# A change to a kernel

A Trainium2 kernel in raw Bass. Each change is traced through the code before it is run; then its result is given, and at the end why.

## The inputs

From the reference program:

~~~python
D_MODEL = 1024
BATCH = 1
SEQ = 512
DEPTH = 2
PLE_DIM = 256
ROPE_THETA = 500000.0
MAX_POS_OFFSET = 4096
A_HEAD_DIM = 64
A_HEADS = D_MODEL // (2 * A_HEAD_DIM)
A_ROT = A_HEAD_DIM // 4
A_PATTERNS = ((128, 1), (512, 4), (2048, 16))
B_HEADS = D_MODEL // 128
B_Q_LORA = 3 * D_MODEL // 8
B_KV_LORA = D_MODEL // 4
B_NOPE = 64
B_ROPE = 32
B_V = 64
C_HEAD_DIM = 64
C_HEADS = D_MODEL // (2 * C_HEAD_DIM)
C_ROT = C_HEAD_DIM // 4
D_FF = 256 * math.ceil(8 * D_MODEL / 3 / 256)
CONV_WIDTH = 3
Q_BLOCK = 128
LN_EPS = 1e-5
RMS_EPS = 1e-6
NEG_INF = -1e30
N_AB = (DEPTH + 1) // 2
N_C = DEPTH // 2
ALPHA = (2 * DEPTH) ** 0.25
BETA = (8 * DEPTH) ** -0.25
A_WIDTH = A_HEADS * A_HEAD_DIM
AB_IN = 3 * A_WIDTH + B_Q_LORA + B_KV_LORA + B_ROPE
AB_MIX = A_WIDTH + B_HEADS * B_V
C_QK = C_HEADS * 2 * C_HEAD_DIM
C_MIX = C_HEADS * 2 * C_HEAD_DIM
N_BRANCH = 4
BRANCH_WIDTH = D_MODEL // N_BRANCH
HEAD_DIM = 64
NSA_HEADS = BRANCH_WIDTH // HEAD_DIM
NSA_CMP_LEN = 32
def setup_inputs(seed=0):
    out = dict(first_inputs(seed))
    for name, value in second_inputs(seed + 1).items():
        if name != "x":
            out[name + "_2"] = value
    return out
def setup_inputs(seed=0):
    import zlib
    import numpy as np
    out = dict(_drawn_inputs(seed))
    spreads = {}
    factors = {'ab_q_norm': 8.0,
     'ab_kv_norm': 8.0,
     'c_subln': 8.0,
     'ffn_conv_b': 7.645,
     'cmp_pos_2': 5.358,
     'cmp_b1_2': 21.996,
     'cmp_b2_2': 8.0}
    for name, (base, spread) in spreads.items():
        noise = np.random.default_rng([zlib.crc32(name.encode()), seed]).standard_normal(out[name].shape)
        drawn = base * np.exp(spread * noise) if base else spread * noise
        out[name] = __import__('jax').numpy.asarray(drawn.astype(out[name].dtype))
    for name, factor in factors.items():
        out[name] = (out[name] * factor).astype(out[name].dtype)
    return out
~~~

## The kernel

This version passes the check below. Parts that the changes do not touch are left out, as marked.

~~~python
import math
from contextlib import ExitStack
import numpy as np
import concourse.bass as bass
from concourse import mybir
F32 = mybir.dt.float32
F32R = mybir.dt.float32r
BF16 = mybir.dt.bfloat16
I32 = mybir.dt.int32
ALU = mybir.AluOpType
ACT = mybir.ActivationFunctionType
AX_X = mybir.AxisListType.X
# ... lines 13 to 16 left out
ST = S // P
# ... lines 18 to 105 left out
        kind, at = key[0], key[1:]
# ... lines 107 to 296 left out
UNITS = attention_units()
TURNS = [(u, i) for u in UNITS for i in range(ST)]
TURN_AT = {key: n for n, key in enumerate(TURNS)}
GROUPS = list(dict.fromkeys(group_of(u) for u in UNITS))
GROUP_AT = {u: GROUPS.index(group_of(u)) for u in UNITS}
# ... lines 302 to 327 left out
def build(nc, dram, out):
    ctx = ExitStack()
    with ctx:
        def sb(name, shape, dt=F32):
            return ctx.enter_context(nc.sbuf_tensor(name, shape, dt))
        def sem(name):
            return ctx.enter_context(nc.semaphore(name))
# ... lines 335 to 357 left out
        rowsum = sb("rowsum", [P, 8])
        rownorm = sb("rownorm", [P, 8])
# ... lines 360 to 363 left out
        neg_lam = sb("neg_lam", [P, 8])
# ... lines 365 to 368 left out
        psum = [banks[:, i, :] for i in range(8)]
# ... lines 370 to 403 left out
        mix = place(48, KD, S)
        pos_raw, pos_f = mix[:, 0, :].bitcast(I32), mix[:, 1, :]
        lam_in = mix[:, 2, 0:4 * HD]
        masks_in = place(48 + 6, S + P)
        angle, turns, rest = z[:, 0:2, :], z[:, 2:4, :], z[:, 4:6, :]
        kpe = place(132, S)
        lat_square = z[:, 1:6, :]
        lat = mix[:, 3:8, :]
# ... lines 412 to 421 left out
        square = place(64, KD, S)
# ... lines 423 to 489 left out
        squared, summed, std_ready, normed = sem("squared"), sem("summed"), sem("std_ready"), sem("normed")
        scored, maxed, exped, scaled = sem("scored"), sem("maxed"), sem("exped"), sem("scaled")
        c_summed, c_upper_ready = sem("c_summed"), sem("c_upper_ready")
        second_upper, second_split = sem("second_upper"), sem("second_split")
        turned, pt_stored, weighed, attended = sem("turned"), sem("pt_stored"), sem("weighed"), sem("attended")
# ... lines 495 to 497 left out
        square_added, late_summed, variance = sem("square_added"), sem("late_summed"), sem("variance")
        x_joined = sem("x_joined")
        drift_turned = sem("drift_turned")
        drift_squared, drift_ready, recentered = sem("drift_squared"), sem("drift_ready"), sem("recentered")
        conv_mid, conv_done, gelu_done, hid_ready = (sem("conv_mid"), sem("conv_done"), sem("gelu_done"),
                                                     sem("hid_ready"))
        conv_mid2 = sem("conv_mid2")
        p_projected, p_kept = sem("p_projected"), sem("p_kept")
        p_loaded, ple_sig, ple_term, x_ple = sem("p_loaded"), sem("ple_sig"), sem("ple_term"), sem("x_ple")
        kpe_spread = sem("kpe_spread")
        first_values = sem("first_values")
        inverted, p0_scaled = sem("inverted"), sem("p0_scaled")
        c_inverse, c_spread = sem("c_inverse"), sem("c_spread")
        constants_bf = sem("constants_bf")
        stored, prepared, spread = sem("stored"), sem("prepared"), sem("spread")
        compress_step, cleared, gated = sem("compress_step"), sem("cleared"), sem("gated")
        sig_ready, merged, merge_link, x_next = sem("sig_ready"), sem("merged"), sem("merge_link"), sem("x_next")
        out_stored = sem("out_stored")
        T = {}
        T["v"] = Tally([("A", i) for i in range(4)] + [("B", i) for i in range(4)] + [("C", i) for i in range(8)])
        T["squared"], T["summed"], T["std"], T["normed"] = Tally(), Tally(), Tally(), Tally()
        for n in range(5):
            T["squared"].add(("lat", n))
# ... lines 521 to 524 left out
        def plan_ln(i):
            for n in range(KD):
                T["squared"].add(("ln", i, n)), T["normed"].add(("ln", i, n))
# ... lines 528 to 538 left out
        for n in range(C_HEADS):
            T["squared"].add(("C", n)), T["normed"].add(("C", n))
# ... lines 541 to 543 left out
        for i in range(DEPTH + 1):
            for n in range(KD):
                T["squared"].add(("rms", i, n)), T["normed"].add(("rms", i, n))
            T["summed"].add(("rms", i)), T["std"].add(("rms", i))
        T["parts"] = Tally([("x", 0, n) for n in range(KD)] + [("lat", n) for n in range(5)])
        for layer in range(DEPTH):
            keys = [("mix", layer, n) for n in range(KD)] + [("p", layer)] + [("ln", 2 * layer, n) for n in range(KD)]
# ... lines 551 to 569 left out
        first_c = TURN_AT[("C", 0), 0]
# ... lines 571 to 580 left out
        def out_bank(u):
            return psum[6] if len(u) == 3 else psum[6 + GROUP_AT[u] % 2]
# ... lines 583 to 611 left out
        def _(pe):
# ... lines 613 to 699 left out
            def scores(u, i, q, k, extra, causal=False, in_parts=None):
                t = TURN_AT[(u, i)]
                if t >= 2:
                    pe.wait_ge(maxed if u[0] == "A" else exped, 2 * t - 2)
# ... lines 704 to 719 left out
            def heads_in_pairs(units, q, k, v, extra, causal=False, seed=None, between=None, last_rope=None,
                               second=None, opened=None, in_parts=None):
                turns = [(u, i) for u in units for i in range(ST)]
                halves = [(u, h) for u in units for h in range(2)]
                def values(u, h, tiles):
                    g = GROUP_AT[u]
                    opens = not seed or u[0] == "fox"
                    last = 2 * h + 1 if causal else ST - 1
                    for t in tiles:
                        if t == 0:
                            pe.wait_ge(pt_stored, TURN_AT[(u, 2 * h + 1)] + 1)
                            if h == 0 and seed and u[0] != "win":
                                pe.wait_ge(attended, g)
                                if u[0] == "slc":
                                    seed(u)
                            elif h == 0 and not seed and g >= 2:
                                pe.wait_ge(attended, g - 1)
                        lo = max(t * P - 2 * P * h, 0) if causal else 0
                        for c in range(2):
                            mm = pe.matmul(out_bank(u)[HD * c:HD * c + HD, 2 * P * h + lo:2 * P * h + 2 * P], v(u, t, c),
                                           pt_half[:, h, c, t, lo:2 * P], start=(opens and h == 0 and t == 0),
                                           stop=(t == last), skip_group_check=True)
                    if h == 1 and tiles[-1] == last and u[0] != "slc":
                        mm.then_inc(weighed, 1)
# ... lines 744 to 746 left out
                for u, i in turns[:AHEAD]:
# ... lines 748 to 757 left out
                for n, (u, i) in enumerate(turns):
                    if n + AHEAD < len(turns):
                        scores(*turns[n + AHEAD], q, k, extra, causal, in_parts)
                    t = TURN_AT[(u, i)]
# ... lines 762 to 776 left out
            def heads_blended(units, q, k, v, rhs, in_parts):
                turns = [(u, i) for u in units for i in range(ST)]
                def values(u, t):
                    g = GROUP_AT[u]
                    if t == 0:
                        pe.wait_ge(pt_stored, TURN_AT[(u, ST - 1)] + 1)
                        pe.wait_ge(attended, g - 1)
                    mm = pe.matmul(psum[6 + g % 2], v(u, t), pt_of(u)[:, t, :], start=(t == 0), stop=(t == ST - 1),
                                   skip_group_check=True)
                    if t == ST - 1:
                        mm.then_inc(weighed, 1)
                for u, i in turns[:ST - 1]:
# ... lines 789 to 795 left out
                for n, (u, i) in enumerate(turns):
                    if n + ST - 1 < len(turns):
                        scores(*turns[n + ST - 1], q, k, lambda u: [], in_parts=in_parts)
                    t = TURN_AT[(u, i)]
# ... lines 800 to 810 left out
                    if n >= ST:
                        values(turns[n - ST][0], i)
# ... lines 813 to 817 left out
            def residual_norm(i):
# ... lines 819 to 830 left out
                for n in range(SQUARES_ODD if i % 2 else KD - 1, KD):
                    pe.wait_ge(squared, T["squared"][("ln", i, n)])
# ... lines 833 to 835 left out
            def sum_squares(key, bank, count, tile, names=None):
                for n in range(count):
                    pe.wait_ge(squared, T["squared"][names(n) if names else key + (n,)])
# ... lines 839 to 964 left out
            def mixer_b():
                pe.wait_ge(parts_ready, T["parts"][("lat", 4)])
                for i in range(3):
                    w = arrived(("qup", i))
                    for c in range(2):
                        n = 2 * i + c
                        if n >= 4:
                            pe.wait_ge(attended, GROUP_AT[("A", n - 2)] + 1)
# ... lines 973 to 1004 left out
            def heads_ab(kind):
# ... lines 1006 to 1039 left out
                heads_in_pairs([u for u in UNITS if u[0] == kind], q, k, v, lambda u: [],
# ... lines 1041 to 1058 left out
            def heads_c():
# ... lines 1060 to 1065 left out
                heads_blended([u for u in UNITS if u[0] == "C"], lambda u, c: qk_c[half(c), u[1], :],
                              lambda u, c: qk_c[half(c), 8 + u[1], :], lambda u, t: v_c[:, t, u[1] * P:u[1] * P + P],
                              lambda k: both(moving_c, np.s_[:, k, :]), parts_c)
                for n in range(C_HEADS):
                    g, rows = n // 4, slice(32 * (n % 4), 32 * (n % 4) + 32)
                    pe.wait_ge(squared, T["squared"][("C", n)])
                    mm = pe.matmul(psum[g][rows, :], ones[:, 0:32], square[:, n, :], start=True, stop=True)
# ... lines 1073 to 1081 left out
            def sum_rms(i):
                pe.wait_ge(squares_summed, i + 1)
                mm = pe.matmul(psum[7][:], ones, early_sum, start=True, stop=False, skip_group_check=True)
                for n in range(EARLY_RMS[i], KD):
                    pe.wait_ge(squared, T["squared"][("rms", i, n)])
                    mm = pe.matmul(psum[7][:], ones, z[:, n, :], start=False, stop=(n == KD - 1), skip_group_check=True)
                mm.then_inc(summed, 1)
            def compress(layer, i):
# ... lines 1090 to 1092 left out
                for l in range(8):
# ... lines 1094 to 1096 left out
                    at, last = 8 * i + l, i == 3 and l == 7
                    pe.matmul(psum[3][:, 0:4 * CMP_N], w[0][:, l * P:l * P + P],
                              blocks[:, at].rearrange("p a c n -> p (a c n)"), start=(at == 0), stop=last,
                              skip_group_check=True)
                    mm = pe.matmul(psum[3][:, 0:2 * CMP_N], w[1][:, l * P:l * P + P],
                                   blocks[:, at, 0].rearrange("p c n -> p (c n)"), start=False, stop=last,
# ... lines 1103 to 1132 left out
            def project_second(layer):
# ... lines 1134 to 1181 left out
                def pool_products():
                    prepared_at("pooled")
                    for g in range(4):
                        rows = slice(HD * (g % 2), HD * (g % 2) + HD)
                        at = lo + 192 + HD * (g // 2)
                        pe.matmul(psum[4 + g][rows, :], small_w[rows, at:at + HD], mix[rows, 2 + g // 2, :], start=True,
# ... lines 1188 to 1191 left out
            def heads_second(layer):
# ... lines 1193 to 1199 left out
                def gate_third(n):
                    if n == len(turns) - 1:
# ... lines 1202 to 1218 left out
                turns = [(u, i) for u in UNITS if len(u) == 3 and u[1] == layer for i in range(ST)]
# ... lines 1220 to 1224 left out
                heads_in_pairs([u for u in UNITS if len(u) == 3 and u[1] == layer], None, None, v, extra, in_parts=parts_second, causal=True, seed=seed,
# ... lines 1226 to 1291 left out
        def _(act):
            linked = [0]
            def link(ins):
                linked[0] += 1
                ins.then_inc(link_act, 1)
                act.wait_ge(link_act, linked[0])
            def raw(job, dst, src, scale=1.0, bias=None):
                if bias is None:
                    ins = act.activation(dst, src, ACT.Copy, scale=scale)
# ... lines 1301 to 1303 left out
            def raw_upper(job, src, scale=1.0, late=False):
# ... lines 1305 to 1308 left out
                act.activation(hi, src, ACT.Copy, scale=scale).then_inc(rope_raw, 1)
            def upper(key, dst, src):
                act.activation(dst, src, ACT.Copy).then_inc(hi_ready, 1)
            def values(keys, blk, dst, src):
                act.wait_ge(block_done, done(blk))
                for i, _ in enumerate(keys):
                    act.activation(dst(i), src(i), ACT.Copy).then_inc(v_stored, 1)
# ... lines 1316 to 1318 left out
            def attention(units, causal=False, masked=False, between=None):
                turns = [(u, i) for u in units for i in range(ST)]
                def copy_turned(u, i):
                    t = TURN_AT[(u, i)]
                    act.wait_ge(turned, t + 1)
                    kt, lo = i + 1 if causal else ST, i % 2 * P
                    act.activation(pt_half[:, i // 2, :, 0:kt, lo:lo + P],
                                   banks[:, 4:6, 0:kt * P].rearrange("p c (k q) -> p c k q", k=kt),
                                   ACT.Copy).then_inc(pt_stored, 1)
                for n, (u, i) in enumerate(turns):
                    t = TURN_AT[(u, i)]
                    w = (i + 1) * P if causal else S
                    for c in range(2):
# ... lines 1332 to 1335 left out
                        act.activation(p, p if masked else psum[2 * (t % 2) + c][:, 0:w], ACT.Exp, bias=negmax[:, at:at + 1],
                                       scale=-1.0 if masked else 1.0, accum_out=rowsum[:, at:at + 1]).then_inc(exped, 1)
                    if between:
                        between(n)
                    if n:
                        copy_turned(*turns[n - 1])
                copy_turned(*turns[-1])
                if between:
                    between(len(turns))
            def attention_c(units):
                turns = [(u, i) for u in units for i in range(ST)]
                def copy_turned(u, i):
                    t, g = TURN_AT[(u, i)], GROUP_AT[u]
                    act.wait_ge(turned, t + 1)
                    if i == 0:
                        act.wait_ge(weighed, g - 1)
                    act.activation(pt_of(u)[:, :, i * P:i * P + P], psum[4 + t % 2].rearrange("p (k q) -> p k q", k=ST),
# ... lines 1353 to 1361 stand in the diff
                    act.wait_ge(turned, max(t - 2, first_c))
                    if n >= 3:
                        copy_turned(*turns[n - 3])
                    for c in range(2):
                        act.wait_ge(maxed, 2 * t + c + 1)
                        at = 2 * (t % 4) + c
                        act.activation(blend_slot(t, c), psum[2 * (t % 2) + c], ACT.Exp, bias=negmax[:, at:at + 1],
                                       accum_out=rowsum[:, at:at + 1]).then_inc(exped, 1)
# ... lines 1370 to 1372 left out
                    if i == 3 and n > 2 * ST:
                        finish(units[n // ST - 2])
                act.activation(table_in[:, 1:2], col("eps_ln"), ACT.Sqrt)
                for at in turns[-3:]:
                    copy_turned(*at)
                for u in units[-2:]:
                    finish(u)
# ... lines 1380 to 1382 left out
            def setup():
# ... lines 1384 to 1403 left out
                act.activation(neg_lam[:, 2:4], neg_lam[:, 0:2], ACT.Exp).then_inc(setup_act, 1)
            def mixer_a():
                act.wait_ge(constants_bf, 3)
                for n in range(5):
                    act.wait_ge(block_done, done(("lat", n)))
                    act.activation(lat[:, n, :], psum[n % 4][:], ACT.Copy).then_inc(lat_raw, 1)
                    act.wait_ge(lat_raw, n + 1)
                    act.activation(lat_square[:, n, :], lat[:, n, :], ACT.Square).then_inc(squared, 1)
# ... lines 1412 to 1419 left out
            def mixer_b():
# ... lines 1421 to 1423 left out
                for h in range(B_HEADS):
                    act.wait_ge(block_done, done(("qup", 1 + h // 4)))
                    bank = psum[2 + h // 2 if h < 4 else 4 + h // 2]
                    act.activation(q_b[0:B_NOPE, h, :], bank[HD * (h % 2):HD * (h % 2) + HD, :], ACT.Copy,
                                   scale=B_QK ** -0.5).then_inc(qb_stored, 1)
                act.wait_ge(block_done, done(("kvk", 0)))
                for h in range(B_HEADS):
                    act.activation(k_b[0:B_NOPE, h, :], psum[h // 2][HD * (h % 2):HD * (h % 2) + HD, :],
                                   ACT.Copy).then_inc(kb_stored, 1)
            def split_mix(layer, last, tiles):
                act.wait_ge(block_done, done(last))
                for n in tiles:
                    act.wait_ge(normed, T["normed"][("C", n)])
                    upper(("mix", layer, n), moving[0][:, n, :], mix[:, n, :])
            def scaled_ahead(i):
# ... lines 1439 to 1442 left out
                for n in range(direct(i), KD):
                    act.activation(tiles[:, n, :], x[:, n, :], ACT.Copy, scale=ALPHA).then_inc(prescaled, 1)
            def keep_first_p(layer, n):
# ... lines 1446 to 1449 left out
                act.activation(first_p[n], psum[FIRST_P_BANK[n]][:], ACT.Copy).then_inc(p_kept, 1)
            def norm_squares(i):
                src = z_ffn if i % 2 else z
                if i % 2 == 0:
                    act.wait_ge(p_loaded, 16 * (i // 2 + 1))
                    act.wait_ge(parts_ready, T["parts"][("mix", i // 2, KD - 1)])
# ... lines 1456 to 1458 left out
                for n in range(KD):
# ... lines 1460 to 1471 left out
                    act.activation(dst, src[:, n, :], ACT.Square).then_inc(squared, 1)
                act.wait_ge(mean_ready, i + 1)
                act.activation(drift, psum[5][:], ACT.Copy, scale=1.0 / D).then_inc(drift_ready, 1)
                act.activation(table_in[:, 1:2], col("eps_ln"), ACT.Sqrt)
                act.wait_ge(drift_turned, i + 1)
                act.activation(drift_16[:, :], each_32(std[:, 1, :]), ACT.Square).then_inc(drift_squared, 1)
# ... lines 1478 to 1488 left out
            def feed_forward(i):
                layer = i // 2
                n0 = AT[("gate", layer, 0)]
                with act.Fori(0, KF // 2) as it:
                    for par in range(2):
# ... lines 1494 to 1502 left out
                        act.activation(hid[0][:, 2 * it + par, :], gelu_t[:, par, :], ACT.Copy).then_inc(hid_hi, 1)
# ... lines 1504 to 1522 left out
            def heads_ab(kind):
# ... lines 1524 to 1529 left out
                def values_between(n):
# ... lines 1531 to 1536 left out
                    for st in (2 * n, 2 * n + 1):
                        act.activation(v_ab[:, st, :], psum[4 + st][:], ACT.Copy).then_inc(v_stored, 1)
                attention([u for u in UNITS if u[0] == kind], masked=kind == "A",
                          between=last_keys if kind == "A" else values_between)
            def mixer_c():
                for half in range(2):
                    act.wait_ge(block_done, done(("vC", 4 * half + 3)))
                    for st in range(ST):
                        act.activation(v_c[:, st, S * half:S * half + S], psum[4 * (1 - half) + st][:],
                                       ACT.Copy).then_inc(v_stored, 1)
                for t in range(15):
                    if t and c_in_parts(t - 1) is not None:
                        act.wait_ge(c_summed, c_in_parts(t - 1) + 1)
                        act.activation(c_upper[:, c_in_parts(t - 1), :], psum[4 + ROPE_AT[("qkC", t - 1)] % 2][:],
                                       ACT.Copy).then_inc(c_upper_ready, 1)
                    act.wait_ge(block_done, done(("qkC", t)))
                    raw_upper(("qkC", t), psum[C_BANK[t]][:], HD ** -0.5 if t < 8 else 1.0)
            def heads_c():
                attention_c([u for u in UNITS if u[0] == "C"])
# ... lines 1556 to 1558 left out
            def gain(i, n):
# ... lines 1560 to 1563 left out
                if i < DEPTH:
                    act.activation(gained[0][:, n, :], x[:, n, :], ACT.Copy,
                                   scale=col("norm2_g", KD * i + n)).then_inc(hi_ready, 1)
                act.activation(z[:, n, :], x[:, n, :], ACT.Square).then_inc(squared, 1)
# ... lines 1568 to 1574 left out
            def store(dst, src, func=ACT.Copy, **more):
                act.activation(dst, src, func, **more).then_inc(stored, 1)
            def project_second(layer):
                at = lambda key: act.wait_ge(block_done, done(key))
                def upper_second(key, src, scale=1.0):
                    if key[0] != "f":
                        act.wait_ge(roped, ROPE_AT[(key, layer)] + 1)
                    act.activation(second_parts[key][0][:, :], src, ACT.Copy, scale=scale).then_inc(second_upper, 1)
                act.wait_ge(prepared, T["prepared"][("small", layer)])
                store(gate_sig, mix[:, 4, :], ACT.Sigmoid)
                store(mix[:, 6, :], mix[:, 4, :], ACT.Identity, bias=col("fox_bias", layer))
                act.wait_ge(prepared, T["prepared"][("kskw", layer)])
                for c, key in enumerate(("ks", "kw")):
                    rows = slice(HD * c, HD * c + HD)
                    act.activation(ksw[0:HD, c, :], mix[rows, 5, :], ACT.Copy)
                    raw((key, layer), ksw[HD:P, c, :], mix[rows, 5, :])
# ... lines 1591 to 1593 left out
                for c in range(2):
                    rows = slice(HD * c, HD * c + HD)
                    ins = act.activation(blocks[rows, :, 0, c, :], blocks_x[rows], ACT.Copy)
# ... lines 1597 to 1601 left out
                link(act.activation(mix[:, 7, :], mix[:, 6, :], ACT.Abs))
                link(act.activation(mix[:, 7, :], mix[:, 7, :], ACT.Exp, scale=-1.0))
                store(mix[:, 0, :], mix[:, 7, :], ACT.Ln, bias=ones[:, 0:1])
# ... lines 1605 to 1639 left out
                for g in range(4):
                    act.wait_ge(spread, 6 * layer + g + 3)
                    rows = slice(HD * (g % 2), HD * (g % 2) + HD)
                    store(mix[rows, 2 + g // 2, :], psum[4 + g][rows, :],
                          scale=col("pool_scale", 2 * layer + g // 2, rows))
            def upper_w1(layer, i):
                n = AT[("w1", layer, i)]
                act.wait_ge(full[n % RING], 16 * (n // RING) + 16)
                for h, spent in enumerate((half_done, block_done)):
                    at = slice(h * BLK // 2, (h + 1) * BLK // 2)
                    act.wait_ge(spent, n - RING + 1)
                    act.activation(w_parts[0][:, n % RING, at], ring[:, n % RING, at], ACT.Copy).then_inc(w1_upper, 1)
            def heads_second(layer):
# ... lines 1653 to 1657 left out
                attention([u for u in UNITS if len(u) == 3 and u[1] == layer], causal=True, between=gate_raw)
            def merge(layer):
# ... lines 1660 to 1663 left out
                for t in GATE_ORDER:
                    act.wait_ge(gated, KD * layer + GATE_ORDER.index(t) + 1)
                    upper(("branch", layer, t), branch[0][:, t, :], mix[:, t, :])
# ... lines 1667 to 1686 left out
        def _(dve):
            linked = [0]
            def link(ins):
                linked[0] += 1
                ins.then_inc(link_dve, 1)
                dve.wait_ge(link_dve, linked[0])
# ... lines 1693 to 1701 left out
            def rope_second(job, tile, sin, outs=None, late_bank=None):
# ... lines 1703 to 1708 left out
                for out, at in outs or [(tile, slice(0, rows))]:
                    ins = dve.tensor_tensor(out, bank[at], tile[at], ALU.add)
                ins.then_inc(roped, 1)
            def rope(job, tile, rows, cos, sin, n=S, outs=None):
# ... lines 1713 to 1717 left out
                for out, at in outs or [(tile, slice(0, rows))]:
                    ins = dve.tensor_tensor(out, tile[at], tmp[at], ALU.add)
# ... lines 1720 to 1743 left out
            def attention(units, evacuate, causal=False, masked=False, gate=None, first=()):
                turns = [(u, i) for u in units for i in range(ST)]
                def normalised(u, i):
                    t = TURN_AT[(u, i)]
                    at = 2 * (t % 4)
                    w = (i + 1) * P if causal else S
                    dve.wait_ge(exped, 2 * t + 2)
                    link(dve.reciprocal(rownorm[:, at:at + 2], rowsum[:, at:at + 2]))
                    for c in range(2):
                        p, by = prob_slot(u, t, c)[:, 0:w], rownorm[:, at + c:at + c + 1]
                        g = gate(u, c, i) if gate else None
                        dve.tensor_scalar(p, p, by, g, ALU.mult, ALU.bypass if g is None else ALU.mult).then_inc(scaled, 1)
                def finish(u):
                    g = GROUP_AT[u]
                    dve.wait_ge(weighed, g + 1)
                    dve.tensor_copy(evacuate(u), out_bank(u)).then_inc(attended, 1)
                pending = [step if type(step) is tuple else (0, step) for step in first]
                for n, (u, i) in enumerate(turns):
                    t = TURN_AT[(u, i)]
# ... lines 1763 to 1775 left out
                    if n:
                        normalised(*turns[n - 1])
                    before = units[max(n // ST - 1, 0)]
                    if i == 3 and n > ST and before[0] != "slc":
                        finish(before)
                    elif pending and pending[0][0] <= n:
                        pending.pop(0)[1]()
                normalised(*turns[-1])
                finish(units[-1])
                for _, step in pending:
                    step()
            def setup():
# ... lines 1788 to 1801 left out
                step(dve.tensor_scalar(turns[:, :, :], angle[:, :, :], 1.0 / (2 * math.pi), 12582912.0, ALU.mult, ALU.add))
                step(dve.tensor_scalar(turns[:, :, :], turns[:, :, :], -12582912.0, None, ALU.add))
                step(dve.scalar_tensor_tensor(out=rest[:, :, :], in0=turns[:, :, :], scalar=-TWO_PI[0],
                                              in1=angle[:, :, :], op0=ALU.mult, op1=ALU.add))
                for part in TWO_PI[1:]:
                    step(dve.scalar_tensor_tensor(out=rest[:, :, :], in0=turns[:, :, :], scalar=-part,
# ... lines 1808 to 1812 left out
                step(dve.tensor_reduce(neg_lam[:, 0:2], lam_in.rearrange("p (a b) -> p a b", a=2)[:, :, 0:HD], AX_X, ALU.add))
# ... lines 1814 to 1819 left out
                step(dve.tensor_tensor(neg_lam[:, 4:5], neg_lam[:, 3:4], neg_lam[:, 2:3], ALU.subtract))
                link(dve.tensor_scalar(neg_lam[:, 5:6], neg_lam[:, 4:5], -LAMBDA_INIT, None, ALU.add))
                dve.memset(neg_lam[:, 4:5], 1.0)
                dve.tensor_scalar(neg_lam[:, 6:7], col("subln"), 1.0 - LAMBDA_INIT, None, ALU.mult)
# ... lines 1824 to 1845 left out
            def latent_norms():
                steps = []
                for j, (name, lo, hi) in enumerate((("q_norm", 0, 3), ("kv_norm", 3, 5))):
                    def invert(j=j):
                        dve.wait_ge(std_ready, T["std"][("lat", j)])
                        inverse(rstd[:, j, :], std[:, j, :], slice(0, P))
                    steps.append(invert)
# ... lines 1853 to 1861 left out
            def mixed_steps():
                def split(n):
                    dve.wait_ge(block_done, done(("qup", 2) if n < 3 else ("kvv", 0)))
                    dve.wait_ge(attended, GROUP_AT[("A" if n < 4 else "B", n % 4)] + 1)
                    split_here(("mix", 0, n), n, mix[:, n, :])
# ... lines 1867 to 1885 left out
            def split_mix(layer, tiles):
                for n in tiles:
                    lower(("mix", layer, n), both(moving, np.s_[:, n, :]), mix[:, n, :])
            def heads_ab(kind):
                if kind == "A":
                    dve.wait_ge(later_in, 16 * N_LATER)
                attention([u for u in UNITS if u[0] == kind], lambda u: mix[:, (0 if u[0] == "A" else 4) + u[1], :],
                          masked=kind == "A", first=latent_steps() if kind == "A" else mixed_steps())
            def add_early(tiles, n, early, summed_all):
                ins = dve.tensor_tensor(early_sum, tiles[:, 0, :] if n == 1 else early_sum, tiles[:, n, :], ALU.add)
                if n == early - 1:
                    ins.then_inc(summed_all, 1)
                else:
                    link(ins)
# ... lines 1900 to 1903 left out
            def add_squares(i, n):
                dve.wait_ge(squared, T["squared"][("ln", i, n)])
# ... lines 1906 to 1909 left out
            def residual(i):
# ... lines 1911 to 1943 left out
                link(ins)
# ... lines 1945 to 1957 left out
                link(dve.tensor_tensor(late_sum, z[:, 4, :], z[:, 5, :], ALU.add))
# ... lines 1959 to 1965 left out
            def norm(i):
# ... lines 1967 to 1983 left out
                link(dve.transpose(scaled_bank(i, 1), psum[7][:]))
# ... lines 1985 to 1990 left out
                link(dve.reciprocal(inverse_tmp[:, :], std_16[:, :]))
                by = rstd[:, 0, :] if i % 2 else psum[7][:]
                link(dve.transpose(by, inverse_tmp[:, :].unsqueeze(2).broadcast_to([P, S // 32, 32])))
# ... lines 1994 to 2007 left out
            def join_parts():
                for n in range(KD):
                    hi, lo = both(moving, np.s_[:, n, :])
                    ins = dve.tensor_tensor(x[:, n, :], hi.bitcast(F32), lo.bitcast(F32), ALU.add)
# ... lines 2012 to 2061 left out
            def mixer_c():
# ... lines 2063 to 2070 left out
                    dve.wait_ge(c_summed, n + 1)
                    dve.wait_ge(c_upper_ready, n + 1)
                    dve.tensor_tensor(c_lower[:, t, :], bank, c_upper[:, n, :].bitcast(F32), ALU.subtract).then_inc(roped, 1)
                for t in range(15):
                    if t and c_in_parts(t - 1) is not None:
                        rope_parts_second(t - 1)
                    elif t:
                        rope_second(("qkC", t - 1), qk_c[:, t - 1, :], sin_a)
# ... lines 2079 to 2090 stand in the diff
                    dve.wait_ge(inverted, n + 1)
# ... lines 2092 to 2097 stand in the diff
                    dve.tensor_reduce(negmax[:, 2 * (t % 4):2 * (t % 4) + 2], banks[:, 2 * (t % 2):2 * (t % 2) + 2, :], AX_X, ALU.max,
                                      negate=True).then_inc(maxed, 2)
                    if n == 0:
# ... lines 2101 to 2116 stand in the diff
                    link(dve.reciprocal(inverse_tmp[:, :], rstd[:, g, :].rearrange("p (b r) -> p b r", r=32)[:, :, 0]))
                    ins = dve.transpose(rstd[:, g, :], inverse_tmp[:, :].unsqueeze(2).broadcast_to([P, S // 32, 32]))
                    ins.then_inc(c_inverse, 1)
                    dve.wait_ge(c_inverse, g + 1)
                for n in range(C_HEADS):
                    dve.wait_ge(c_spread, n + 1)
                    dve.scalar_tensor_tensor(out=mix[:, n, :], in0=mix[:, n, :], scalar=neg_lam[:, 6:7],
                                             in1=psum[4 + n % 4][:], op0=ALU.mult, op1=ALU.mult).then_inc(normed, 1)
# ... lines 2125 to 2134 left out
            def add_square(i, n):
                if n:
                    dve.wait_ge(squared, T["squared"][("rms", i, n)])
# ... lines 2138 to 2141 left out
            def rms(i):
# ... lines 2143 to 2150 left out
                def rstd_in_bank():
                    link(dve.transpose(psum[7][:], inverse_tmp[:, :].unsqueeze(2).broadcast_to([P, S // 32, 32])))
                    scale_bank("kcvc", kcvc, psum[0])
                def behind(n):
                    lower(("h2", i, n), both(moving, np.s_[:, n, :]), psum[4 + n % 3][:])
                    if n == 1:
                        scale_bank("small", mix[:, 4, :], psum[1])
                    if n == 4:
                        scale_bank("kskw", mix[:, 5, :], psum[2])
# ... lines 2160 to 2162 left out
            def project_second(layer):
# ... lines 2164 to 2167 left out
                dve.memset(mix[:, 1, :], 0.0).then_inc(cleared, 1)
# ... lines 2169 to 2175 left out
                for j in range(2):
                    ins = dve.tensor_tensor(
# ... lines 2178 to 2181 left out
                for c in range(2):
                    rows = slice(HD * c, HD * c + HD)
                    ins = dve.tensor_tensor(blocks[rows, :, 1, c, :], blocks_x[rows], blocks[rows, :, 0, c, :].bitcast(F32),
# ... lines 2185 to 2188 left out
                def lower_second(key, src, scale=1.0):
                    hi, lo = second_parts[key]
                    dve.wait_ge(second_upper, SECOND_UPPER.index(key) + 1 + len(SECOND_UPPER) * layer)
# ... lines 2192 to 2206 left out
                link(dve.tensor_copy(hid_sum[:, 1, :], psum[3][:, 2 * CMP_N:4 * CMP_N]))
                dve.tensor_tensor(hid_sum[:, 0, :], psum[3][:, 0:2 * CMP_N], hid_sum[:, 1, :], ALU.add).then_inc(prepared, 1)
                stored_at("ln")
                link(dve.scalar_tensor_tensor(out=mix[:, 6, :], in0=mix[:, 6, :], scalar=0.0, in1=mix[:, 0, :],
                                              op0=ALU.min, op1=ALU.subtract))
                link(dve.tensor_tensor_scan(mix[:, 7, :], mix[:, 6, :], mix[:, 1, :], 0.0, ALU.add, ALU.add))
                hi, lo = decay_q1[:, :], mix[:, 6, :]
                link(dve.tensor_copy(hi, mix[:, 7, :]))
                link(dve.tensor_tensor(lo, mix[:, 7, :], hi.bitcast(F32), ALU.subtract))
                dve.wait_ge(compress_step, 4 * layer + 2)
                for h in range(4):
                    rows = slice(32 * h, 32 * h + 32)
                    ins = dve.tensor_tensor(vc_bd[rows, h // 2, HD * (h % 2):HD * (h % 2) + HD], psum[3][rows, 0:HD],
# ... lines 2220 to 2223 left out
                for odd in range(2):
                    s8 = psum[6 + odd][:, 0:2 * P].rearrange("p (a n) -> p a n", n=CMP_N)
                    best = cmp_negmax[:, 8 * odd:8 * odd + 8]
                    link(dve.tensor_reduce(best, s8, AX_X, ALU.max, negate=True))
                    ins = dve.tensor_tensor(
# ... lines 2229 to 2234 left out
                link(dve.tensor_reduce(total, rows, AX_X, ALU.add))
                link(dve.reciprocal(total, total))
                link(dve.tensor_tensor(share, share, gate_col[:, :, 0:4], ALU.mult))
                dve.tensor_tensor(cmp_p.rearrange("p (a n) -> p a n", n=CMP_N), rows,
                                  total.unsqueeze(2).broadcast_to([P, 16, CMP_N]), ALU.mult).then_inc(prepared, 1)
                for name, rows in (("fox_k", decay_k[:, :]), ("fox_q0", decay_q0[:, :]), ("fox_q1", decay_q1[:, :])):
                    link(dve.tensor_scalar(rows, hi.bitcast(F32), col(name, 0), col(name, 2), ALU.mult, ALU.add))
                    ins = dve.scalar_tensor_tensor(out=rows, in0=lo, scalar=col(name, 1), in1=rows.bitcast(F32), op0=ALU.mult,
# ... lines 2243 to 2252 left out
                step = lambda dst, src, w: link(dve.tensor_tensor(dst[:, :, 2 * w:end], src[:, :, 2 * w:end],
                                                                  src[:, :, w:end - w], ALU.add))
                def mean(src, g):
                    rows = slice(HD * (g % 2), HD * (g % 2) + HD)
                    link(dve.tensor_tensor(mix[rows, 2 + g // 2, :], src[rows, g // 2, PAD:end],
# ... lines 2258 to 2266 left out
                dve.tensor_tensor(mix[:, 2:4, :], mix[:, 2:4, :], u[:, :, PAD:end], ALU.subtract).then_inc(prepared, 1)
# ... lines 2268 to 2272 left out
            def convolution_steps(layer):
                steps = []
                for t in range(2):
                    def taps(t=t):
                        y = mix[:, 4 + t, :]
                        wcol = lambda k: col("conv2_w", 6 * layer + 2 * k + t)
                        link(dve.tensor_scalar(y, conv_u[:, t, 0:S], wcol(0), None, ALU.mult))
                        link(dve.scalar_tensor_tensor(out=y, in0=conv_u[:, t, 1:1 + S], scalar=wcol(1), in1=y, op0=ALU.mult,
                                                      op1=ALU.add))
                    def last_tap(t=t):
                        y = mix[:, 4 + t, :]
                        link(dve.scalar_tensor_tensor(out=y, in0=conv_u[:, t, 2:2 + S],
# ... lines 2285 to 2289 left out
            def heads_second(layer):
# ... lines 2291 to 2294 left out
                attention([u for u in UNITS if len(u) == 3 and u[1] == layer],
                          lambda u: mix[:, (6 if u[0] == "fox" else 0) + u[2], :], causal=True, gate=gate,
                          first=[(3, step) for step in convolution_steps(layer)])
            def merge(layer):
                for t in GATE_ORDER:
                    if t in (0, 1, 6, 7):
                        dve.wait_ge(attended, GROUP_AT[("win" if t < 2 else "fox", layer, t % 2)] + 1)
                    dve.wait_ge(stored, T["stored"][(f"sg{t}", layer)])
                    dve.tensor_tensor(mix[:, t, :], mix[:, t, :], sg[:, t, :], ALU.mult).then_inc(gated, 1)
                for t in GATE_ORDER:
                    lower(("branch", layer, t), both(branch, np.s_[:, t, :]), mix[:, t, :])
                n0 = AT[("merge", layer, 0, 0)]
                with dve.Fori(0, KD // 4) as it:
                    for d in range(4):
# ... lines 2309 to 2311 left out
                        for i in range(N_BRANCH):
                            ins = dve.tensor_tensor(t[:, i, :], t[:, i, :], psum[4 + i][:], ALU.mult)
                        ins.then_inc(merge_link, 1)
                        dve.wait_ge(merge_link, 16 * it + (4 * d + 1 + 32 * layer))
                        ins = dve.tensor_tensor(t[:, 0:2, :], t[:, 0:2, :], t[:, 2:4, :], ALU.add)
                        ins.then_inc(merge_link, 1)
                        dve.wait_ge(merge_link, 16 * it + (4 * d + 2 + 32 * layer))
                        ins = dve.tensor_tensor(t[:, 0, :], t[:, 0, :], t[:, 1, :], ALU.add)
# ... lines 2320 to 2347 left out
        def _(pool):
# ... lines 2349 to 2361 left out
                    pool.tensor_tensor(w_parts[1][:, s, at], ring[:, s, at], w_parts[0][:, s, at].bitcast(F32),
                                       ALU.subtract).then_inc(split_ready, 1)
            def split_blocks(lo, hi):
                with pool.Fori(lo // RING, hi // RING) as it:
                    for s in range(RING):
                        split(s, RING * it + s, (16 * it + 16, RING * it + (s - RING + 1)))
            def scale_first(units):
                turns = [(u, i) for u in units for i in range(ST)]
# ... lines 2370 to 2375 stand in the diff
            def split_first_p(layer):
                n = AT[("pleproj", layer, 0)]
                pool.wait_ge(full[n % RING], 16 * (n // RING) + 16)
                for h in range(2):
                    at = slice(h * BLK // 2, (h + 1) * BLK // 2)
                    pool.tensor_tensor(first_p_parts[0][:, at], ring[:, n % RING, at], unit[:, 0:1].broadcast_to([P, BLK // 2]),
                                       ALU.mult).then_inc(split_hi, 1)
                    pool.wait_ge(split_hi, 2 * n + (h + 1))
                    pool.tensor_tensor(first_p_parts[1][:, at], ring[:, n % RING, at], first_p_parts[0][:, at].bitcast(F32),
# ... lines 2385 to 2390 left out
            def recentre(i, first, last):
                tiles = z_ffn if i % 2 else z
                pool.wait_ge(drift_ready, i + 1)
                for n in range(first, last):
# ... lines 2395 to 2419 left out
            for layer in range(DEPTH):
                if layer:
                    split_up_to(at, AT[("mixout", layer, 0)] + 1)
                    at = AT[("mixout", layer, 0)] + 1
                    scale_first([u for u in UNITS if u[0] == "C"])
# ... lines 2425 to 2451 left out
~~~

## The check

Each version is built for the chip and then run in the instruction-level simulator with its race detector on. The run must end, and the outputs must be finite and agree with the reference within bounds. A version can fail by a data race, a semaphore race, a deadlock, NaN or inf, wrong values, a read of memory that it has not written, or a refusal by the build. The simulator fills memory that was never written with NaN and refuses most reads of bytes that still belong to an earlier tile.

## Change 1, to the kernel above

~~~diff
--- before.py
+++ after.py
@@ -1353,9 +1353,8 @@
                                    ACT.Copy).then_inc(pt_stored, 1)
                 def finish(u):
                     g = GROUP_AT[u]
-                    act.wait_ge(weighed, g + 1)
-                    act.activation(mix[:, u[1], :], psum[6 + g % 2], ACT.Copy).then_inc(attended, 1)
-                    act.activation(square[:, u[1], :], psum[6 + g % 2], ACT.Square).then_inc(squared, 1)
+                    act.wait_ge(attended, g + 1)
+                    act.activation(square[:, u[1], :], mix[:, u[1], :], ACT.Square).then_inc(squared, 1)
                 act.activation(table_in[:, 0:1], col("eps_ln"), ACT.Exp)
                 for n, (u, i) in enumerate(turns):
                     t = TURN_AT[(u, i)]
@@ -2079,12 +2078,6 @@
                     rope_first(("qkC", t), psum[C_BANK[t]][:], qk_c[:, t, :], cos_a, HD ** -0.5 if t < 8 else 1.0)
             def heads_c():
                 turns = [(u, i) for u in UNITS if u[0] == "C" for i in range(ST)]
-                def invert(n):
-                    t = TURN_AT[turns[n]]
-                    at = 2 * (t % 4)
-                    dve.wait_ge(exped, 2 * t + 2)
-                    link(dve.reciprocal(rownorm[:, at:at + 2], rowsum[:, at:at + 2]))
-                    dve.tensor_tensor(rownorm[:, at:at + 2], rownorm[:, at:at + 2], neg_lam[:, 4:6], ALU.mult).then_inc(inverted, 1)
                 def blend(n):
                     t = TURN_AT[turns[n]]
                     at = 2 * (t % 4)
@@ -2092,6 +2085,10 @@
                     dve.wait_ge(p0_scaled, n + 1)
                     dve.scalar_tensor_tensor(out=blend_slot(t, 0), in0=blend_slot(t, 1), scalar=rownorm[:, at + 1:at + 2],
                                              in1=blend_slot(t, 0), op0=ALU.mult, op1=ALU.add).then_inc(scaled, 2)
+                def finish(u):
+                    g = GROUP_AT[u]
+                    dve.wait_ge(weighed, g + 1)
+                    dve.tensor_copy(mix[:, u[1], :], psum[6 + g % 2]).then_inc(attended, 1)
                 for n, turn in enumerate(turns):
                     t = TURN_AT[turn]
                     dve.wait_ge(scored, t + 1)
@@ -2101,16 +2098,17 @@
                         rope_second(("qkC", 14), qk_c[:, 14, :], sin_a)
                     if n >= 2:
                         blend(n - 2)
-                    if n >= 1:
-                        invert(n - 1)
+                    if turn[1] == 3 and n > 2 * ST:
+                        finish(UNITS[UNITS.index(turn[0]) - 2])
                     if n == 5:
                         rope_first(("qkC", 15), psum[7][:], qk_c[:, 15, :], cos_a, late=True)
                     elif n == 8:
                         rope_second(("qkC", 15), qk_c[:, 15, :], sin_a, late_bank=psum[7])
                 last = len(turns) - 1
                 blend(last - 1)
-                invert(last)
                 blend(last)
+                for h in (2, 1):
+                    finish(UNITS[UNITS.index(turns[last][0]) + 1 - h])
                 for g in range(2):
                     dve.wait_ge(std_ready, T["std"][("C", g)])
                     link(dve.transpose(rstd[:, g, :], std[:, g, :]))
@@ -2370,6 +2368,8 @@
                 for n, turn in enumerate(turns):
                     t = TURN_AT[turn]
                     at = 2 * (t % 4)
+                    pool.wait_ge(exped, 2 * t + 2)
+                    pool.tensor_tensor(rownorm[:, at:at + 2], neg_lam[:, 4:6], rowsum[:, at:at + 2], ALU.divide).then_inc(inverted, 1)
                     pool.wait_ge(inverted, n + 1)
                     pool.tensor_tensor(blend_slot(t, 0), blend_slot(t, 0), rownorm[:, at:at + 1].broadcast_to([P, S]),
                                        ALU.mult).then_inc(p0_scaled, 1)
~~~

### Trace

1. Hunks in order.
- ACT `attention_c` `finish`: the copy psum[6 + g % 2] → mix and its `attended` increment go. ACT now waits on `attended` and squares mix into `square`.
- DVE `invert` removed: its `exped` wait, its `link`, the rownorm write and the `inverted` increment.
- DVE gains `finish`: waits on `weighed`, copies psum[6 + g % 2] → mix[:, u[1], :], increments `attended`.
- DVE loop: `invert(n - 1)` is replaced by `finish(...)` when i == 3 and n > 8.
- DVE tail: `invert(last)` goes, and `finish` for the last two units comes in.
- Pool `scale_first`: waits `exped`, divides neg_lam[:, 4:6] by rowsum into rownorm, increments `inverted`.

2. Does the divide give the same numbers? The old pair computed 1/rowsum times neg_lam[:, 4:6]. The new line has in0 = neg_lam[:, 4:6] and in1 = rowsum[:, at:at + 2], so the result is 1.0/rowsum0 and neg_lam5/rowsum1. Column 4 holds `dve.memset(neg_lam[:, 4:5], 1.0)`, and column 5 holds the negated lambda. The shapes are [P, 2] on all three operands, all FP32 and all in SBUF, so the ban on GpSimd touching PSUM is not met. The Trainium skill does not say whether `ALU.divide` is accepted on GpSimd. This remains a residual risk.

3. Are the Pool inputs ready? rowsum for turn t comes from two Exp activations, each with `.then_inc(exped, 1)`. `pool.wait_ge(exped, 2 * t + 2)` covers both. neg_lam was written in DVE setup. The path to Pool is DVE setup, then the DVE reduce with `maxed`, then ACT's `act.wait_ge(maxed, 2 * t + c + 1)`, then `exped`. DVE is a strict FIFO queue and many waits lie between, so the values have landed. Pool's next read of rownorm follows its own `pool.wait_ge(inverted, n + 1)`. The same wait also carries the former guard on blend_slot, since `exped` 2t+2 is now waited on directly.

4. Can Pool overwrite rownorm too soon? Slot at = 2(t % 4) was last read by blend(t-4). DVE iteration t-1 contains blend(t-3), which precedes reduce(t). Exp(t) needs reduce(t), and Pool needs Exp(t). Thus turn 4 of C writes slot 0 only after blend(0) at iteration 2 and blend(1) at iteration 3. For turn 0 the older readers are the preceding DVE attention, which is earlier on DVE's queue than reduce(0). On the reading side, `dve.wait_ge(inverted, n + 1)` stands in `blend`, followed by the `p0_scaled` wait. Both columns are ordered.

5. The removed `exped` wait also guarded negmax and rowsum. Does anything replace it? reduce(t) overwrites the negmax of t-4. Before it, blend(t-3) waited `p0_scaled`, which implies Pool saw `exped` for t-3 and therefore for t-4. Exp(t) overwrites rowsum of t-4. It follows reduce(t), hence blend(t-3), hence `inverted` t-3, hence Pool's divide for t-4. For n = 31 the chain is blend(28) at iteration 30, which covers 27. The score banks have their own PE wait, `exped` at 2t-2. The chain is one turn longer but still short enough.

6. Which units does DVE finish? n = 11: turn[0] is C2, minus 2 gives C0. n = 15 gives C1, and n = 31 gives C5. The tail h = 2, 1 gives C6 and C7. ACT takes units[n // 4 - 2] at the same n and then units[-2:], so the squared order is unchanged. All eight happen exactly once, in group order, so `attended` g+1 names the right unit.

7. Does this deadlock? PE issues values(C0, 3) at its n = 7 and scores for turn 11 at its n = 8. DVE iteration 11 waits for scored turn 11, so weighed for C0 has already been issued ahead of it on PE. PE first needs that finish at n = 12, where `pe.wait_ge(attended, g - 1)` stands for C2. DVE supplies it at iteration 11 after blend(9), which needs only exps and Pool scaling of turn 9. ACT at n = 11 waits for attended after its Exp(11), and nothing DVE needs up to finish(C0) lies behind that wait.
Middle: C3 is weighed at PE n = 19 and finished by DVE at 23; C5's values at PE n = 24 need it at that point only as attended g-1, that is C3. Its group count is met at iteration 23, and iteration 23 needs scores from PE n = 20 only.

8. The tail. DVE does blend(30) and blend(31) and then finish(C6), which needs PE n = 31. PE n = 31 needs the scaled blends, already issued. C7's values need attended for C5, given at DVE iteration 31, and pt_stored from ACT's last three `copy_turned`. ACT performs these before its last two `finish` calls. Its finish(C5) at n = 31 needs DVE iteration 31, whose blend(29) depends on Exp(29). No cycle closes.

9. PSUM hazards. DVE reads bank 6 + g % 2 after `weighed`. PE's next start on that bank waits for `attended` through g-2. The skill's PSUM page says two engines on one bank and quadrant at once is an error; here the semaphore separates them, and ACT no longer reads these banks in `finish`. Bank 7's late rope reads are at n = 5 and 8, before the first finish at 11. The `c_spread` products into banks 4 to 7 come after the squares are summed, and squares now follow `attended`, so DVE's bank reads are ordered too. The copy reads PSUM and writes FP32 SBUF, which is legal for VectorE.

10. mix hazards. ACT reads mix[:, u[1], :] after `attended` g+1, which only DVE now increments in this phase. DVE later rewrites mix in place after `c_spread`, which depends on the summed squares and so on ACT's read. Earlier users of mix in layer 0 are far upstream: weighed depends on pt_stored from ACT and on scaled from DVE. `square` keeps its writer. Its values are identical, since mix is an FP32 copy of the same bank.

11. Semaphore races: `inverted` has one incrementer (Pool), `attended` one (DVE), `exped` one (ACT). Previously ACT and DVE shared `attended` between phases, so the new form is simpler.

12. Weighing: no ordering fault was found. The riskiest new access is Pool's write of rownorm and read of rowsum; they are closed by `exped` at 2t+2 forwards and by blend(t-3) ahead of reduce(t) backwards. What remains is the acceptance of divide on GpSimd, and PE and rope lines left out. The forecast is a pass.

Verdict before the run: it passes the check (chance of passing: 83 in 100).

### Result

The version was refused by the build.

~~~text
AssertionError: tensor_tensor on nc.gpsimd: divide with in0 dt.float32, in1 dt.float32 and out dt.float32 has no Pool-engine datapath: with a floating-point out the Pool engine runs only pow, or add, subtract and mult on floating-point inputs (neuron-cc: NCC_IBIR766 "the Pool engine only supports pow/add/subtract/mult for float TensorTensor", or NCC_IXCG966 / NCC_IXCG083 when in0 is a 32- or 64-bit integer); use nc.vector.tensor_tensor
  line 2449, in kernel: build(nc, dram, out)
  line 2345, in build: @block.gpsimd
  line 2424, in _: scale_first([u for u in UNITS if u[0] == "C"])
  line 2372, in scale_first: pool.tensor_tensor(rownorm[:, at:at + 2], neg_lam[:, 4:6], rowsum[:, at:at + 2], ALU.divide).then_inc(inverted, 1)
~~~

## Trying a fix

The build refuses line 2372, the FP32 `ALU.divide` that the change added to `scale_first`: with a floating-point out, Pool's `tensor_tensor` runs only pow, add, subtract and mult. Steps 2 and 12 of the trace left this open as a risk and still forecast a pass. No other printed Pool line divides. The repair must form 1/rowsum0 and neg_lam5/rowsum1 on Pool, since moving the division back to DVE would undo half of the change. Raising `rowsum` to -1 and multiplying by `neg_lam[:, 4:6]` does so. Columns 2:4 hold exponentials used only by the setup subtraction, so they can hold -1.0 afterwards. The product reads what pow wrote, so a wait stands between them and `inverted` counts two per turn.

~~~diff
--- before.py
+++ after.py
@@ -1819,4 +1819,5 @@
                 step(dve.tensor_tensor(neg_lam[:, 4:5], neg_lam[:, 3:4], neg_lam[:, 2:3], ALU.subtract))
                 link(dve.tensor_scalar(neg_lam[:, 5:6], neg_lam[:, 4:5], -LAMBDA_INIT, None, ALU.add))
+                link(dve.memset(neg_lam[:, 2:4], -1.0))
                 dve.memset(neg_lam[:, 4:5], 1.0)
                 dve.tensor_scalar(neg_lam[:, 6:7], col("subln"), 1.0 - LAMBDA_INIT, None, ALU.mult)
@@ -2082,5 +2083,5 @@
                     t = TURN_AT[turns[n]]
                     at = 2 * (t % 4)
-                    dve.wait_ge(inverted, n + 1)
+                    dve.wait_ge(inverted, 2 * n + 2)
                     dve.wait_ge(p0_scaled, n + 1)
                     dve.scalar_tensor_tensor(out=blend_slot(t, 0), in0=blend_slot(t, 1), scalar=rownorm[:, at + 1:at + 2],
@@ -2370,6 +2371,8 @@
                     at = 2 * (t % 4)
                     pool.wait_ge(exped, 2 * t + 2)
-                    pool.tensor_tensor(rownorm[:, at:at + 2], neg_lam[:, 4:6], rowsum[:, at:at + 2], ALU.divide).then_inc(inverted, 1)
-                    pool.wait_ge(inverted, n + 1)
+                    pool.tensor_tensor(rownorm[:, at:at + 2], rowsum[:, at:at + 2], neg_lam[:, 2:4], ALU.pow).then_inc(inverted, 1)
+                    pool.wait_ge(inverted, 2 * n + 1)
+                    pool.tensor_tensor(rownorm[:, at:at + 2], rownorm[:, at:at + 2], neg_lam[:, 4:6], ALU.mult).then_inc(inverted, 1)
+                    pool.wait_ge(inverted, 2 * n + 2)
                     pool.tensor_tensor(blend_slot(t, 0), blend_slot(t, 0), rownorm[:, at:at + 1].broadcast_to([P, S]),
                                        ALU.mult).then_inc(p0_scaled, 1)
~~~

Both new operations are on the list in the message, and a sum of exponentials is positive, so the power -1 is finite. Each increment of `inverted` follows Pool's wait for the one before, and both readers wait for `2 * n + 2`. The risks are a left-out reader of `neg_lam[:, 2:4]` or of `inverted`, and a race in the moved evacuation that the refusal hid. These look small, so a pass is likely. Chance of passing: 80 in 100.

The patched version passed the check.

The run confirms that Pool takes `ALU.pow` here; the patched version was not run on a chip. The patch cures the fault for the check and keeps inversion on Pool, giving up the single operation for two with a wait between. "used only by the setup subtraction" guesses at left-out lines. No run tested the `link` on the new memset alone. Inverting with `dve.reciprocal` on the Vector engine, as `invert` did before the change, is another place.

## Why change 1 failed

The rule that decides is the builder's: which operations Pool runs depends on the output and input dtypes, and a refused one stops the build whatever the shapes, waits or data. Before the change, `invert` took the reciprocal and the product with `neg_lam[:, 4:6]` on the Vector engine, and Pool's printed step in `scale_first` was a multiply.

On a chip. The build refuses this version, so no program exists and nothing reaches a chip.

The trace in hindsight. Step 2 found the deciding place and left it open with "This remains a residual risk." Step 12 then forecast a pass. Checking dtype, memory and the PSUM ban was treated as nearly enough, though an engine can also lack the operation itself. The printed code gave a warning rather than a proof: every other `pool.tensor_tensor` whose operation is printed uses `ALU.mult` or `ALU.subtract`, and the inversions printed in full are `dve.reciprocal`. The one new opcode on that engine deserved far more weight than a remainder.

To carry over. When a change moves arithmetic from the Vector engine to GpSimd, check the ALU operation against what that engine runs for the operand dtypes, as well as memory and shape. With a floating-point out, a Pool `tensor_tensor` runs only pow, or add, subtract and mult on floating-point inputs; a divide is refused.
